# A change to a kernel

A Trainium2 kernel in raw Bass. Each change is traced through the code before it is run; then its result is given, and at the end why.

## The inputs

From the reference program:

~~~python
D_MODEL = 1024
BATCH = 1
SEQ = 256
DEPTH = 2
DEC_BATCH = 8
DEC_SEQ = 8
PAST_LEN = 2048
PAGE_SIZE = 128
A_HEADS = 8
A_DK = 128
A_DV = D_MODEL // A_HEADS
A_WIDTH_K = A_HEADS * A_DK
A_WIDTH_V = A_HEADS * A_DV
B_HEADS = 4
B_WIDTH = D_MODEL
B_DH = B_WIDTH // B_HEADS
QK_BLOCK = 4
N_QK_BLOCKS = B_WIDTH // QK_BLOCK
CONV_W = 4
CHUNK = 32
D_FF = 2816
N_EXPERTS = 8
TOP_K = 2
N_DENSE = (DEPTH + 1) // 2
N_MOE = DEPTH // 2
ALPHA = (2 * DEPTH) ** 0.25
BETA = (8 * DEPTH) ** -0.25
EPS = 1e-5
NEG = -1e30
TINY = 1e-30
IN_SIZES = (A_WIDTH_K, A_WIDTH_K, A_WIDTH_V, A_WIDTH_V, B_WIDTH, B_WIDTH, B_WIDTH, B_HEADS, B_HEADS, D_MODEL, D_MODEL)
N_IN = sum(IN_SIZES)
kernel_name = 'hgrn2_mlstm_gated_parallel_deepnorm_moe_step'
~~~

The reference program's inputs, by name, type and shape:

~~~text
x_prompt: float32 [1, 256, 1024]
x_sample: float32 [8, 8, 1024]
state_hgrn: float32 [2, 8, 8, 128, 128]
state_mlstm_c: float32 [2, 8, 4, 256, 256]
state_mlstm_n: float32 [2, 8, 4, 256]
state_mlstm_m: float32 [2, 8, 4]
state_conv: float32 [2, 8, 3, 1024]
w_in: float32 [2, 1024, 9224]
lb_param: float32 [2, 1024]
a_norm_g: float32 [2, 1024]
w_pa: float32 [2, 1024, 1024]
conv_w: float32 [2, 4, 1024]
conv_b: float32 [2, 1024]
w_q_blk: float32 [2, 256, 4, 4]
w_k_blk: float32 [2, 256, 4, 4]
b_ig: float32 [2, 4]
b_fg: float32 [2, 4]
b_norm_g: float32 [2, 1024]
w_pb: float32 [2, 1024, 1024]
w_o: float32 [2, 1024, 1024]
ln1_g: float32 [2, 1024]
ln1_b: float32 [2, 1024]
ln2_g: float32 [2, 1024]
ln2_b: float32 [2, 1024]
w_ff_gate: float32 [1, 1024, 2816]
w_ff_up: float32 [1, 1024, 2816]
w_ff_down: float32 [1, 2816, 1024]
w_router: float32 [1, 1024, 8]
b_router: float32 [1, 8]
w_ex_gate: float32 [1, 8, 1024, 2816]
w_ex_up: float32 [1, 8, 1024, 2816]
w_ex_down: float32 [1, 8, 2816, 1024]
~~~

## The kernel

This version passes the check below. Parts that the changes do not touch are left out, as marked.

~~~python
from contextlib import ExitStack
import concourse.bass as bass
from concourse import mybir
P = 128
D = 1024
KC = D // P
SEQ = 256
DB, DS = 8, 8
NS = DB * DS
T = SEQ + NS
TT = [(0, 128), (128, 128), (256, 64)]
DEPTH = 2
# ... lines 13 to 21 left out
UNIT = 2048
# ... lines 23 to 25 left out
MOE_SPLIT = 4
# ... lines 27 to 46 left out
NPAR = 24
LEVELS = 8
STRIP = 32
class Signals:
    def __init__(self, sem, table, tag):
        self.sem, self.table, self.tag, self.count = sem, table, tag, 0
    def done(self, *name):
        self.count += 1
        if name:
            self.table[(self.tag, *name)] = self.count
        return self.sem, 1
    def at(self, *name):
        key = (self.tag, *name)
        return self.sem, self.table[key] if "counted" in self.table else self.table.get(key, 1)
    def last(self):
        return self.sem, self.count
# ... lines 63 to 68 left out
        before = self.user.get(b)
# ... lines 70 to 76 left out
    for hf in range(2):
# ... lines 78 to 109 left out
        at = MIXER.index(("C", i, 0))
        out[at], out[at + 1] = at + 1, at
    for i in (2, 3):
        at = MIXER.index(("S", i, 0))
# ... lines 114 to 165 left out
def build(nc, I, O, table):
    ctx = ExitStack()
    with ctx:
# ... lines 169 to 172 left out
        arena = ctx.enter_context(nc.sbuf_tensor("arena", [P, arena_floats], F32))
# ... lines 174 to 177 left out
        def rounded(name, at, *dims, base=arena_at):
            n = 1
            for d in dims:
                n *= d
            v = nc.alloc_sbuf_tensor_at(name, [P, n], F32R, offset=base + 4 * at)[:, :]
            if len(dims) == 2:
                v = v.rearrange("p (a b) -> p a b", a=dims[0])
            return v
# ... lines 186 to 189 left out
        def view(at, *dims, rows=P, dt=F32, of=None):
            n = 1
            for d in dims:
                n *= d
            v = (arena if of is None else of)[0:rows, at:at + n]
            if dt is not F32:
                v = v.bitcast(dt)
            if len(dims) == 2:
                v = v.rearrange("p (a b) -> p a b", a=dims[0])
            elif len(dims) == 3:
                v = v.rearrange("p (a b c) -> p a b c", a=dims[0], b=dims[1])
            elif len(dims) == 4:
                v = v.rearrange("p (a b c d) -> p a b c d", a=dims[0], b=dims[1], c=dims[2])
            return v
# ... lines 204 to 206 left out
        xh = rounded("tokens_in_high", 0, KC, T)
        xl = rounded("tokens_in_rest", a_x1, KC, T)
        ring = [view(i * UNIT, UNIT, of=weights) for i in range(RING)]
        ring_rest = [rounded(f"mixer_rest{i}", i * UNIT, UNIT, base=weights_at) for i in range(RING)]
        par = view(place(KC * NPAR), KC, NPAR)
# ... lines 212 to 237 left out
        a_x = place(10240)
        a_kt = place(3072)
        a_v = place(3072)
        a_att = place(2048)
        a_g = place(2560)
        a_o = place(2560)
        a_vb = place(3072)
        a_row = place(6 * T)
        a_st = place(T + NS + DB)
        H = 4 * T
        fP = [view(a_u, 4, T), view(a_x, 4, T)]
        qA = [view(a_u + H, 4, T), view(a_x + H, 4, T)]
        kA = view(a_x + 2 * H, 4, T)
        R = view(a_x + 3 * H, 4, T)
        Qe = [view(a_x + 4 * H, 4, T), view(a_x + 5 * H, 4, T)]
        Ke = [view(a_x + 6 * H, 4, T), view(a_x + 7 * H, 4, T)]
        kTok = view(a_kt, 3, D)
        vTok = view(a_v, 3, D)
        attD = view(a_att, 2, 4, P)
        attX = view(a_att + 1024, 4, P)
        attC = view(a_att + 1024, 10, STRIP)
        blanks_att = [view(a_att, 1024), view(a_att + 1536, 512)]
        attS = view(a_att + 1536, HA, NS, rows=NS)
        gS = view(a_g, KC, T)
        oA = view(a_o, KC, T)
        stP = view(a_att + 1024, 4, P)
        qS = view(place(HA * NS), HA, NS)
        decA = view(place(HA * DB), HA, DB)
        kA4 = view(a_x, 2, D)
        vA4 = view(a_x + 2 * D, 2, D)
        interSA = view(a_x + 4 * D, 512)
        qzA = [view(a_x + 6 * H + i * D, 4 * 264) for i in range(2)]
        sqA = view(a_x + 2 * H, KC, T)
        eb = [view(5 * UNIT + i * (T + NS + DB), T + NS + DB, of=weights) for i in range(2)]
        rsA = view(a_x + 2 * H, KC, T)
        oAh = rounded("hgrn_out_high", a_vb, KC, T)
# ... lines 274 to 287 stand in the diff
        qI = view(a_kt + 2048, HA, NS)
        qn = view(a_kt + 2560, HA, NS)
        kB4 = view(a_x + 4 * H, DB, 256)
        vB4 = view(a_kt, DB, 256)
        qzB = [view(a_u + i * D, 4 * 264) for i in range(2)]
        interS = view(a_kt + 2560, 512)
        wW = [view(a_att + i * 448, 448) for i in range(2)]
        sW = [view(a_att + 896 + i * 448, 448) for i in range(2)]
# ... lines 296 to 302 left out
        nrow = view(a_x + 4 * H + 2 * D, P, rows=64)
        nrowP = view(a_x + 4 * H + 2 * D + P, P, rows=8)
        ring = ring + [view(a_row, UNIT)]
        ring_rest = ring_rest + [rounded("mixer_rest4", a_row, UNIT)]
        gaS = view(a_x, KC, T)
        decB = view(place(HB * DB), HB, DB)
        mout = view(place(DB + 1), DB + 1, rows=HB)
        rows = [view(a_row + i * T, T, rows=HB) for i in range(6)]
        bcr = view(a_st, T + NS + DB, rows=HB)
# ... lines 312 to 314 left out
        gbS = view(a_x + 2 * H, KC, T)
        yA = view(a_g, KC, T)
        merged = view(a_o, KC, T)
        hBh = rounded("mlstm_out_high", a_kt, KC, T)
        hBl = rounded("mlstm_out_rest", a_x + 6 * H, KC, T)
        mgh = rounded("merged_high", a_x, KC, T)
        mgl = rounded("merged_rest", a_o, KC, T)
        sqL = view(a_vb, KC, T)
        rstd = view(a_vb + KC * T, T)
        xsum = rstd
        ff_raw = [view(i * UNIT, UNIT, of=weights) for i in FIRST_FREE]
        ff_rest = [rounded(f"dense_rest{i}", i * UNIT, UNIT, base=weights_at) for i in FIRST_FREE]
# ... lines 327 to 340 left out
        rest = [rounded(f"unit_rest{i}", a, UNIT) for i, a in enumerate(split_at)]
# ... lines 342 to 349 left out
        at = [a_row]
# ... lines 351 to 395 left out
        pe_s = Signals(sem("tensor_steps"), table, "pe")
        ac_s = Signals(sem("scalar_steps"), table, "act")
        dv_s = Signals(sem("vector_steps"), table, "dve")
        po_s = Signals(sem("pool_steps"), table, "pool")
        ring_full = [sem(f"ring_full{i}") for i in range(RING + 1)]
        spread_rows = {n: sem(f"rows_spread_{n}") for n in ("kA", "vA", "kB", "vB")}
        load = {n: sem(f"load_{n}") for n in ("x", "par", "conv", "gates", "bias", "w4", "n0", "router", "norm", "x1", "x2")}
# ... lines 403 to 438 left out
        def of(*name):
            return bank[table.get(("bank", *name), 0)]
        def free(sig, *name):
            table[("freed", *name)] = sig.tag
            return sig.done("free", *name)
# ... lines 444 to 467 left out
        def _(pe):
# ... lines 469 to 476 left out
            def first_hidden():
                pe.wait_ge(ff_ul, 2)
                wh, wl = [[w.rearrange("p (k n) -> p k n", k=KC)[:, :, chunk(0)] for w in both] for both in (ff_high[0:2], ff_rest[0:2])]
# ... lines 480 to 491 left out
            def first_projections(l):
                wh, wl = [[w.rearrange("p (k n) -> p k n", k=KC)[:, :, chunk(m)] for m in range(2)]
# ... lines 494 to 498 left out
                else:
                    pe.wait_ge(*dv_s.at("unit rest", l, "f", 0, 0))
# ... lines 501 to 507 left out
                if l == 0:
                    pe.wait_ge(*dv_s.at("unit rest", 0, "f", 0, 0))
# ... lines 510 to 512 left out
                for k in range(KC):
                    pe.wait_ge(*dv_s.at("x rest", l, k))
# ... lines 515 to 519 left out
            def dense():
                first_hidden()
                for m in range(FC):
                    for g, signal in enumerate((ff_gate, ff_up)):
# ... lines 524 to 531 left out
                        wh, wl = [w.rearrange("p (k n) -> p k n", k=KC)[:, :, chunk(m % 2)]
                                  for w in (ff_high[u % FF_SPLIT], ff_rest[u % FF_RAW])]
                        for k in range(KC):
                            mm = turned_product(out, wh[:, k], wl[:, k], x1h[:, k, :], x1l[:, k, :], k == 0, k == KC - 1)
                        mm.then_inc(signal, 1)
                for u in range(FC, NDENSE):
# ... lines 538 to 542 left out
                    wh, wl = [w[:, 0:nf * 512].rearrange("p (f n) -> p f n", f=nf)
                              for w in (ff_high[u % FF_SPLIT], ff_rest[u % FF_RAW])]
                    for f in range(nf):
                        for c in range(4):
                            mm = turned_product(bank[4 * (1 - half) + c][:, 0:T], wh[:, f, chunk(c)], wl[:, f, chunk(c)],
# ... lines 548 to 552 left out
            def project(l, name, i, m, sh, sl, ready=None):
                part = m // 2
                wh, wl = [w.rearrange("p (k n) -> p k n", k=KC)[:, :, chunk(m % 2)] for w in split_at_home(l, name, i, part)]
                if m % 2 == 0:
                    pe.wait_ge(*dv_s.at("unit rest", l, name, i, part))
                out = claim(pe, "G", l, name, i, m)[:, 0:T]
                for k in range(KC):
                    if ready is not None and i == 0 and m == 0:
                        pe.wait_ge(*dv_s.at(ready, l, k // 2 if ready == "hB rest" else k))
                    mm = turned_product(out, wh[:, k], wl[:, k], sh[:, k, :], sl[:, k, :], k == 0, k == KC - 1)
                mm.then_inc(*pe_s.done("mm", l, name, i, m))
                if m % 2 == 1:
                    table[("pe", "unit", l, name, i, part)] = pe_s.count
            def project_rows(l, name, i, m):
                part, t = divmod(m, 3)
                t0, r = TT[t]
                wh, wl = [w.rearrange("p (k n) -> p k n", k=4) for w in split_at_home(l, name, i, part)]
                if t == 0:
# ... lines 571 to 579 stand in the diff
                    table[("pe", "unit", l, name, i, part)] = pe_s.count
            def level(l, hf, lv):
                if lv < 0:
                    a, b = kA, qA[hf]
# ... lines 584 to 605 left out
                else:
# ... lines 607 to 612 left out
                    for c in range(2 if lv <= 2 else 0):
                        for g in range(4):
                            j, o, s = g // 2 * 2 + c, SEQ + STRIP * c, SEQ + STRIP * (g % 2)
# ... lines 616 to 618 left out
            def key_rows(l, hf):
                pe.wait_ge(*dv_s.at("key end", l, hf))
                for t, (t0, r) in enumerate(TT):
                    out = claim(pe, "M", l, "kt", hf, t)
                    for j in range(4):
                        mm = nc.tensor.transpose(out[0:r, chunk(j)], Ke[0][:, j, t0:t0 + r], ident)
                    mm.then_inc(*pe_s.done("kt", l, hf, t))
# ... lines 626 to 632 stand in the diff
                                          start=True, stop=True)
                mm.then_inc(*pe_s.done("o", l, hf, 0))
                out = claim(pe, "L", l, "o", hf, 1)
                for j in range(4):
                    nc.tensor.matmul(out[:, chunk(j)], vTok[:, 0, chunk(4 * hf + j)], attX[:, j, :],
                                     start=True, stop=False)
                    mm = nc.tensor.matmul(out[:, chunk(j)], vTok[:, 1, chunk(4 * hf + j)], attD[:, 1, j, :],
# ... lines 640 to 643 left out
                for j in range(4):
                    h = 4 * hf + j
                    nc.tensor.matmul(out[:, chunk(j)], kTok[:, 0, chunk(h)], vTok[:, 0, chunk(h)], start=True, stop=False)
                    mm = nc.tensor.matmul(out[:, chunk(j)], kTok[:, 1, chunk(h)], vTok[:, 1, chunk(h)],
                                          start=False, stop=True)
                mm.then_inc(*pe_s.done("st", l, hf))
            def hgrn_states(l, u):
                if u == 0:
                    claim(pe, "I", l, "interA")
                    pe.wait_ge(*po_s.at("qzA", l))
# ... lines 654 to 709 left out
            def gates(l):
                pe.wait_ge(*dv_s.at("gates rest", l))
# ... lines 712 to 732 left out
            def gate_columns(l):
                pe.wait_ge(*ac_s.at("wst", l))
                out = claim(pe, "M", l, "col")
                for t, (t0, r) in enumerate(TT):
# ... lines 737 to 739 left out
            def mlstm_spread(l, h):
# ... lines 741 to 745 left out
                nc.tensor.matmul(out[:, 0:T + NS + DB], sel[:, h, :], bcr, start=True, stop=True)\
# ... lines 747 to 755 left out
            def mlstm_keys(l, h):
                for t, (t0, r) in enumerate(TT):
                    out = claim(pe, "L", l, "ktB", h, t)
                    for c in range(2):
                        mm = nc.tensor.transpose(out[0:r, chunk(c)], kB[:, 2 * h + c, t0:t0 + r], ident)
                    mm.then_inc(*pe_s.done("ktB", l, h, t))
            def mlstm_values(l, h):
# ... lines 763 to 769 stand in the diff
                    o = 256 * c
                    nc.tensor.matmul(out[:, o:o + 128], vB[:, 0, v], s[:, 0:128], start=True, stop=True)
                    nc.tensor.matmul(out[:, o + 128:o + 256], vB[:, 0, v], s[:, 128:256], start=True, stop=False)
                    mm = nc.tensor.matmul(out[:, o + 128:o + 256], vB[:, 1, v], s[:, 256:384], start=False, stop=True)
# ... lines 774 to 778 left out
                nc.tensor.matmul(out[:, 256:320], ones[0:NS, :], s[0:NS, 384:448], start=True, stop=False)
# ... lines 780 to 785 left out
                for c in range(2):
                    v = slice(h * 256 + c * P, h * 256 + (c + 1) * P)
                    mm = nc.tensor.matmul(nu[:, 2 * h + c, :], vB[0:NS, 2, v], s[0:NS, 384:448],
# ... lines 789 to 792 left out
                for c in range(2):
                    kc = slice(h * 256 + c * P, h * 256 + (c + 1) * P)
                    for t in range(2):
                        mm = nc.tensor.matmul(out[:, c * 256:(c + 1) * 256], kTB[:, t, kc],
                                              vB[:, t, h * 256:(h + 1) * 256], start=t == 0, stop=t == 1)
                mm.then_inc(*pe_s.done("cP", l, h))
                out = claim(pe, "M", l, "nn", h)
                for c in range(2):
# ... lines 801 to 803 left out
                    mm = nc.tensor.matmul(out[:, 8 * c:8 * c + 8], kTB[0:NS, 2, kc], seg[0:NS, :], start=True, stop=True)
                mm.then_inc(*pe_s.done("nn", l, h))
            def sampled_mlstm(l, b):
# ... lines 807 to 812 left out
                if b % 4 == 0:
                    pe.wait_ge(*po_s.at("qzB", l, b // 4))
# ... lines 815 to 821 left out
                if b == 0:
                    pe.wait_ge(spread_rows["kB"], 16 * HB * DB * (l + 1))
                    pe.wait_ge(spread_rows["vB"], 16 * HB * DB * (l + 1))
# ... lines 825 to 875 left out
            def experts(ps, first=False):
# ... lines 877 to 892 left out
                def columns(n, kind, tile, part):
# ... lines 894 to 903 left out
                    wh, wl = [w[n % MOE_SPLIT].rearrange("p (k n) -> p k n", k=ks) for w in (high, rest)]
# ... lines 905 to 910 left out
                def down(n, tile, part):
# ... lines 912 to 917 left out
                    wh, wl = [w[n % MOE_SPLIT].rearrange("p (f n) -> p f n", f=2) for w in (high, rest)]
# ... lines 919 to 990 left out
            pe.wait_ge(*po_s.at("ident"))
# ... lines 992 to 1001 left out
            def parameters():
                pe.wait_ge(load["par"], 16 * 9)
# ... lines 1004 to 1006 left out
                mm.then_inc(*pe_s.done("par"))
# ... lines 1008 to 1100 left out
        def _(act):
            def copy_out(l, dst, name, i, m, rows=P, cols=T, key=None):
                act.wait_ge(*pe_s.at("mm", l, name, i, m))
                nc.scalar.activation(dst, of(l, name, i, m)[0:rows, 0:cols], ACT.Copy)\
                    .then_inc(*free(ac_s, l, name, i, m))
                table[("act", "v", l, name, i, m)] = ac_s.count
            def unit_high(l, w):
# ... lines 1108 to 1119 left out
                nc.scalar.activation(split_at_home(l, *u)[0], place_, ACT.Copy).then_inc(*ac_s.done("unit high", l, *u))
# ... lines 1121 to 1127 left out
                take(l, name, i, m)
                next_high(l, name, i, m)
            def take(l, name, i, m):
                if name in TOKENS_STILL:
# ... lines 1132 to 1139 stand in the diff
                    copy_out(l, qA[i][:, m, :], name, i, m)
                elif name == "g":
                    copy_out(l, gS[:, 4 * i + m, :], name, i, m)
                elif name == "bu":
# ... lines 1144 to 1147 left out
                    nc.scalar.activation(U[:, c, UP:UP + SEQ], of(l, name, i, m)[:, 0:SEQ], ACT.Copy)\
                        .then_inc(*ac_s.done())
                    nc.scalar.activation(U[:, c, UP + SEQ:].rearrange("p (b u) -> p b u", b=DB)[:, :, UP:],
                                         of(l, name, i, m)[:, SEQ:T].rearrange("p (b u) -> p b u", b=DB), ACT.Copy)\
# ... lines 1152 to 1170 left out
            def decays(l, hf, lv):
                h, n = 1 << lv, T if lv <= 2 else SEQ
                if lv == 0:
                    act.wait_ge(*ac_s.at("log f", l, hf))
                    act.wait_ge(*po_s.at("R", l, hf))
# ... lines 1176 to 1185 left out
            def key_end(l, hf):
# ... lines 1187 to 1189 left out
                nc.scalar.activation(qS[:, 4 * hf:4 * hf + 4, :], fP[hf][:, :, SEQ:T], ACT.Exp).then_inc(*ac_s.done())
# ... lines 1191 to 1210 left out
            def dense_high(u):
# ... lines 1212 to 1215 left out
                nc.scalar.activation(ff_high[u % FF_SPLIT][:, 0:n], ff_raw[u % FF_RAW][:, 0:n], ACT.Copy).then_inc(ff_uh, 1)
            def hidden_high_d(m):
                act.wait_ge(ff_h, m + 1)
                nc.scalar.activation(hTh[:, m, :], hid_d[m % 2], ACT.Copy).then_inc(ff_hh, 1)
# ... lines 1220 to 1235 left out
            def expert_high(ps, n):
# ... lines 1237 to 1239 left out
                nc.scalar.activation(high[n % MOE_SPLIT], raw[n % MOE_RAW], ACT.Copy).then_inc(mo_high, 1)
            def experts(ps):
                def tokens_high(x):
                    act.wait_ge(mo_gath, NE * ps + x + 1)
                    for i in range(2):
                        nc.scalar.activation(xgh[x % 2][:, 4 * i:4 * i + 4, :],
                                             bank[5 + i].rearrange("p (k t) -> p k t", k=4), ACT.Copy).then_inc(mo_xh, 1)
                    nc.scalar.activation(gsl[x % 2], bank[7][:, T:T + 1], ACT.Copy)
                    nc.scalar.activation(selT[x % 2], bank[7][:, 0:T], ACT.Copy).then_inc(mo_st, 1)
# ... lines 1249 to 1258 left out
                def outputs_high(x):
                    if x > 0:
                        act.wait_ge(mo_sc, NE * NP * ps + NP * x)
                    for i in range(2):
                        nc.scalar.activation(ysh[:, 512 * i:512 * i + 512], bank[3 + i], ACT.Copy).then_inc(mo_yh, 1)
# ... lines 1264 to 1315 left out
            def parameters():
                act.wait_ge(*pe_s.at("par"))
                nc.scalar.activation(par, of(0, "par")[:, 0:KC * NPAR].rearrange("p (c n) -> p c n", c=KC), ACT.Copy)\
                    .then_inc(*free(ac_s, 0, "par"))
# ... lines 1320 to 1324 left out
            for l in range(DEPTH):
                for name in ("f", "q"):
                    for m in range(4):
# ... lines 1328 to 1331 left out
                        if name == "q" and m == 0:
                            act.wait_ge(*pe_s.at("n0", l))
                            nc.scalar.activation(n0T, of(l, "n0")[:, 0:64], ACT.Copy).then_inc(*free(ac_s, l, "n0"))
# ... lines 1335 to 1392 left out
                nc.scalar.activation(gwh, gw, ACT.Copy).then_inc(*ac_s.done("gates high", l))
# ... lines 1394 to 1418 left out
                nc.scalar.activation(interSA, of(l, "interA"), ACT.Copy).then_inc(*free(ac_s, l, "interA"))
# ... lines 1420 to 1428 left out
                for c in range(KC):
                    act.wait_ge(*pe_s.at("qB", l, c))
                    nc.scalar.activation(qB[:, c, :], of(l, "qB", c)[:, 0:T], ACT.Copy).then_inc(*free(ac_s, l, "qB", c))
# ... lines 1432 to 1440 left out
                nc.scalar.activation(colA[0:NS, 2, :], of(l, "col")[0:NS, 16:24], ACT.Copy).then_inc(*free(ac_s, l, "col"))
# ... lines 1442 to 1470 left out
                def roots():
# ... lines 1472 to 1479 left out
                    nc.scalar.activation(nrow, of(l, "nrow")[0:64, 0:P], ACT.Copy).then_inc(*ac_s.done())
                    nc.scalar.activation(nrowP, of(l, "nrow")[0:8, P:2 * P], ACT.Copy).then_inc(*free(ac_s, l, "nrow"))
                    table[("act", "nro", l)] = ac_s.count
                def hgrn_high(h):
                    act.wait_ge(*dv_s.at("oA", l, h))
                    if h == 0:
                        act.wait_ge(spread_rows["vB"], 16 * HB * DB * (l + 1))
                    nc.scalar.activation(oAh[:, h, :], oA[:, h, :], ACT.Copy).then_inc(*ac_s.done("oA high", l, h))
                def mlstm_high(h):
                    v = slice(2 * h, 2 * h + 2)
                    act.wait_ge(*dv_s.at("hBo", l, h))
                    nc.scalar.activation(hBh[:, v, :], hB[:, v, :], ACT.Copy).then_inc(*ac_s.done("hB high", l, h))
                open_gates = {"ga": gaS, "bo": boS, "gb": gbS}
                for name, i, part in TAIL:
                    if name == "C":
# ... lines 1495 to 1497 left out
                        if i == DB - 1:
                            act.wait_ge(*pe_s.at("interB", l, i))
                            nc.scalar.activation(interS, of(l, "interB"), ACT.Copy).then_inc(*free(ac_s, l, "interB"))
# ... lines 1501 to 1531 left out
                for k in range(KC):
                    act.wait_ge(*dv_s.at("merged", l, k))
                    nc.scalar.activation(mgh[:, k, :], merged[:, k, :], ACT.Copy).then_inc(*ac_s.done("merged high", l, k))
# ... lines 1535 to 1556 left out
        def _(dve):
# ... lines 1558 to 1562 left out
            def masks():
                dve.wait_ge(*po_s.at("iota"))
# ... lines 1565 to 1576 left out
                dve.wait_ge(*po_s.at("ident"))
# ... lines 1578 to 1595 left out
            def unit_rest(l, w):
                u = SPLIT[w]
                dve.wait_ge(*ac_s.at("unit high", l, *u))
                wh, wl = split_at_home(l, *u)
                nc.vector.tensor_tensor(wl, unit_at(l, *u)[0], wh, ALU.subtract).then_inc(*dv_s.done("unit rest", l, *u))
# ... lines 1601 to 1609 left out
            for t, (t0, r) in enumerate(TT):
                for i in range(2):
                    dve.wait_ge(*ac_s.at("xin high", t, i))
                    ins = nc.vector.tensor_tensor(xl[:, 4 * i:4 * i + 4, t0:t0 + r],
                                                  of(0, "xin", t, i).rearrange("p (c t) -> p c t", c=4)[:, :, 0:r],
                                                  xh[:, 4 * i:4 * i + 4, t0:t0 + r], ALU.subtract)
                    ins.then_inc(*free(dv_s, 0, "xin", t, i))
            for k in range(KC):
                table[("dve", "x rest", 0, k)] = dv_s.count
            unit_rest(0, 0)
            def lower_bounds_less_max():
                dve.wait_ge(*ac_s.at("par"))
                nc.vector.tensor_tensor(lbt, par[:, :, 0], par[:, :, 1], ALU.max).then_inc(*dv_s.done())
                settle()
                for i in range(DEPTH):
                    nc.vector.tensor_tensor(lbc[:, i, 0, :], par[:, :, i], lbt, ALU.subtract).then_inc(*dv_s.done("lb max"))
            def lower_bounds():
# ... lines 1627 to 1629 left out
                nc.vector.reciprocal(lbt, lbt).then_inc(*dv_s.done())
                settle()
                nc.vector.tensor_tensor(lbc[:, 1, 0, :], lbc[:, 1, 0, :], lbt, ALU.mult).then_inc(*dv_s.done())
                nc.vector.memset(lbc[:, 0, 0, :], 0.0).then_inc(*dv_s.done())
# ... lines 1634 to 1639 stand in the diff
                    h = 4 * hf + j
                    nc.vector.tensor_scalar(fP[hf][:, j, :], fP[hf][:, j, :], lbc[:, l, 1, h:h + 1], lbc[:, l, 0, h:h + 1],
                                            ALU.mult, ALU.add).then_inc(*dv_s.done())
                settle()
# ... lines 1644 to 1648 left out
            def operands(l, hf, lv):
                h, n = 1 << lv, T if lv <= 2 else SEQ
# ... lines 1651 to 1656 left out
            def update(l, hf, lv):
                h, n = 1 << lv, T if lv <= 2 else SEQ
# ... lines 1659 to 1667 left out
            def collect(l, hf, lv):
# ... lines 1669 to 1692 left out
                if lv == 4:
                    settle()
                    dve.wait_ge(*po_s.at("att", l))
# ... lines 1696 to 1837 left out
            def blanks(l):
# ... lines 1839 to 1841 left out
                nc.vector.memset(xtk[NS:P, 2, :], 0.0).then_inc(*dv_s.done())
                nc.vector.tensor_tensor(after_, causal, ident, ALU.subtract).then_inc(*dv_s.done())
            def vector_moe(l):
                dve.wait_ge(*po_s.at("moe"))
# ... lines 1846 to 1904 left out
            for l in range(DEPTH):
# ... lines 1906 to 1915 left out
                for hf in range(2):
                    settle()
                    for lv in range(LEVELS):
                        update(l, hf, lv)
                        operands(l, hf, lv)
                        if lv == 0:
                            if hf == 0:
                                unit_rest(l, 3 + HOMES)
                            else:
# ... lines 1925 to 1930 stand in the diff
                    nc.vector.tensor_tensor(Ke[0], Ke[0], kA, ALU.mult).then_inc(*dv_s.done("key end", l, hf))
                    dve.wait_ge(*ac_s.at("qS", l, hf))
                    q = qS[:, 4 * hf:4 * hf + 4, :]
                    nc.vector.tensor_tensor(q, q, qA[hf][:, :, SEQ:T], ALU.mult).then_inc(*dv_s.done("qS", l, hf))
# ... lines 1935 to 1945 left out
                nc.vector.tensor_tensor(gwl, gw, gwh, ALU.subtract).then_inc(*dv_s.done("gates rest", l))
# ... lines 1947 to 1974 left out
                Ml = rows[3][:, SEQ + DS - 1:T:DS]
                bl = rows[4][:, SEQ + DS - 1:T:DS]
# ... lines 1977 to 1980 left out
                nc.vector.tensor_tensor(mout[:, DB:DB + 1], rows[3][:, SEQ - 1:SEQ], rows[4][:, SEQ - 1:SEQ], ALU.add)\
# ... lines 1982 to 1985 left out
                nc.vector.tensor_tensor(bcr[:, T:T + NS].rearrange("p (b t) -> p b t", b=DB), m3,
                                        rows[3][:, SEQ:T].rearrange("p (b t) -> p b t", b=DB), ALU.subtract)\
                    .then_inc(*dv_s.done())
                nc.vector.tensor_tensor(bcr[:, T + NS:], m0r[:, l, :], Ml, ALU.subtract).then_inc(*dv_s.done())
                nc.vector.tensor_scalar(rows[5][:, 0:SEQ], rows[2][:, 0:SEQ], rows[3][:, SEQ - 1:SEQ], None, ALU.subtract)\
                    .then_inc(*dv_s.done())
                nc.vector.tensor_tensor(rows[5][:, SEQ:T].rearrange("p (b t) -> p b t", b=DB),
                                        rows[2][:, SEQ:T].rearrange("p (b t) -> p b t", b=DB),
# ... lines 1994 to 1996 left out
                def hgrn_state(u):
# ... lines 1998 to 2008 left out
                                if j < 3:
                                    ins.then_inc(*dv_s.done())
                            ins.then_inc(*free(dv_s, l, "dS", b, q))
# ... lines 2012 to 2017 stand in the diff
                        dve.wait_ge(*po_s.at("U", l))
                        dve.wait_ge(*pe_s.at("level", l, 1, 7))
                    for c in range(KC):
                        us = uS[:, c, SEQ:T].rearrange("p (b t) -> p b t", b=DB)
                        uw = U[:, c, UP + SEQ:].rearrange("p (b u) -> p b u", b=DB)[:, :, j:j + DS]
                        w = par[:, c, PAR["cw"] + 4 * l + j:PAR["cw"] + 4 * l + j + 1]
                        for dst, src in ((uS[:, c, 0:SEQ], U[:, c, j:j + SEQ]), (us, uw)):
# ... lines 2025 to 2033 left out
                    settle()
                nc.vector.tensor_copy(cvg[:, :, 0:UP], U[:, :, SEQ:SEQ + UP]).then_inc(*dv_s.done())
                nc.vector.tensor_copy(cvg[:, :, UP:27].rearrange("p c (b r) -> p c b r", b=DB),
# ... lines 2037 to 2042 stand in the diff
                    nc.vector.tensor_tensor(dst.rearrange("p c (n j) -> p c n j", n=32),
                                            w4.unsqueeze(2).broadcast_to([P, KC, 32, 4]),
                                            blk4.unsqueeze(1).unsqueeze(3).broadcast_to([P, KC, 32, 4]), ALU.mult)\
# ... lines 2046 to 2049 left out
                nc.vector.tensor_copy(oA[:, :, SEQ:T], of(l, "oS").rearrange("p (h t) -> p h t", h=HA))\
                    .then_inc(*free(dv_s, l, "oS"))
                table[("dve", "oS", l)] = dv_s.count
# ... lines 2053 to 2055 left out
                def head_weights(h):
# ... lines 2057 to 2063 left out
                    nc.vector.scalar_tensor_tensor(w[0:NS, 384:448], Mb[0:NS, 256:320], colA[0:NS, 2, h:h + 1], own8[0:NS, :],
                                                   ALU.subtract, ALU.max).then_inc(*free(dv_s, l, "spread", h, 0))
                    table[("dve", "w", l, h)] = dv_s.count
                    dve.wait_ge(*ac_s.at("eb", l, h))
                    q3 = qI[:, 2 * h:2 * h + 2, :]
                    nc.vector.tensor_tensor(q3, qB[:, 2 * h:2 * h + 2, SEQ:T],
                                            eb[h % 2][:, T:T + NS].unsqueeze(1).broadcast_to([P, 2, NS]), ALU.mult)\
                        .then_inc(*dv_s.done())
                    nc.vector.tensor_copy(decB[:, h, :], eb[h % 2][:, T + NS:]).then_inc(*dv_s.done())
# ... lines 2073 to 2094 left out
                def head_outputs(h):
# ... lines 2096 to 2105 left out
                    nc.vector.tensor_copy(rdS[:, h, :], rd[h % 2][:, SEQ:T]).then_inc(*dv_s.done())
# ... lines 2107 to 2135 left out
                def hgrn_rest(h):
                    dve.wait_ge(*ac_s.at("oA high", l, h))
                    nc.vector.tensor_tensor(oAl[:, h, :], oA[:, h, :], oAh[:, h, :], ALU.subtract)\
                        .then_inc(*dv_s.done("oA rest", l, h))
# ... lines 2140 to 2157 left out
                def mlstm_rest(h):
                    v = slice(2 * h, 2 * h + 2)
                    dve.wait_ge(*ac_s.at("hB high", l, h))
                    nc.vector.tensor_tensor(hBl[:, v, :], hB[:, v, :], hBh[:, v, :], ALU.subtract)\
                        .then_inc(*dv_s.done("hB rest", l, h))
# ... lines 2163 to 2212 left out
                def merged_rest(k):
                    dve.wait_ge(*ac_s.at("merged high", l, k))
                    nc.vector.tensor_tensor(mgl[:, k, :], merged[:, k, :], mgh[:, k, :], ALU.subtract)\
                        .then_inc(*dv_s.done("merged rest", l, k))
# ... lines 2217 to 2230 left out
                for i in range(2):
                    for m in range(4):
                        k = 4 * i + m
                        dve.wait_ge(*pe_s.at("mm", l, "wo", i, m))
                        if k == 0:
                            nc.vector.tensor_tensor(x1T[:, 0, :], xl[:, 0, :], xh[:, 0, :], ALU.add).then_inc(*dv_s.done())
# ... lines 2237 to 2250 left out
                if l % 2 == 0:
# ... lines 2252 to 2254 left out
                    for k in range(KC):
                        dve.wait_ge(*ac_s.at("x high 2", l, k))
                        nc.vector.scalar_tensor_tensor(xl[:, k, :], x1T[:, k, :], col("b2", l, k), xh[:, k, :],
                                                       ALU.add, ALU.subtract).then_inc(*dv_s.done("x rest", l + 1, k))
# ... lines 2259 to 2277 left out
        def _(pool):
# ... lines 2279 to 2282 left out
            nc.gpsimd.memset(ident, 0.0).then_inc(*po_s.done())
            nc.gpsimd.memset(ones, 1.0).then_inc(*po_s.done())
            nc.gpsimd.memset(eps, EPS).then_inc(*po_s.done())
            nc.gpsimd.memset(one_of, 0.0).then_inc(*po_s.done())
            nc.gpsimd.memset(keep, 1.0).then_inc(*po_s.done())
            nc.gpsimd.memset(drop, 0.0).then_inc(*po_s.done())
            pool.wait_ge(*po_s.last())
            nc.gpsimd.affine_select(out=ident, in_=ident, compare_op=ALU.not_equal, fill=1.0, base=0,
                                    pattern=[[-1, P]], channel_multiplier=1).then_inc(*po_s.done())
            nc.gpsimd.memset(one_of[:, 3:4], 1.0).then_inc(*po_s.done())
            for dst, v in ((keep, 0.0), (drop, NEG)):
                nc.gpsimd.memset(dst[:, 0:1], v).then_inc(*po_s.done())
                nc.gpsimd.memset(dst[:, SEQ:T:DS], v).then_inc(*po_s.done("ident"))
            nc.gpsimd.iota(rowI, pattern=[[0, P]], base=0, channel_multiplier=1).then_inc(*po_s.done())
            nc.gpsimd.iota(colI, pattern=[[1, P]], base=0, channel_multiplier=0).then_inc(*po_s.done("iota"))
            for l in range(DEPTH):
                if l > 0:
                    pool.wait_ge(*ac_s.at("x high 2", l - 1, KC - 1))
                else:
                    pool.wait_ge(*dv_s.at("x rest", 0, KC - 1))
                for t in (Qe[0], Qe[1], Ke[0], Ke[1]):
# ... lines 2304 to 2309 stand in the diff
                    nc.gpsimd.memset(R, 0.0).then_inc(*po_s.done("R", l, hf))
                    if hf == 0:
                        pool.wait_ge(*dv_s.at("qS", l, 0))
                        pool.wait_ge(*ac_s.at("scT"))
                        nc.gpsimd.memset(U[:, :, 0:UP], 0.0).then_inc(*po_s.done())
                        nc.gpsimd.tensor_copy(U[:, :, UP + SEQ:].rearrange("p c (b u) -> p c b u", b=DB)[:, :, :, 0:UP],
                                              scT[:, :, 24 * l:24 * l + 24].rearrange("p c (b r) -> p c b r", b=DB))\
                            .then_inc(*po_s.done("U", l))
                pool.wait_ge(*ac_s.at("kt", l, 1, 2))
                for i in range(2):
                    nc.gpsimd.memset(qzA[i][:, 0:D], 0.0).then_inc(*po_s.done())
                pool.wait_ge(*po_s.last())
                pool.wait_ge(*dv_s.at("qS", l, 1))
                for i in range(2):
# ... lines 2324 to 2329 stand in the diff
                    pool.wait_ge(*dv_s.at("newS", l, 2 * u + 1))
                    pool.dma_start(O["hgrn_sample"][l, 2 * u:2 * u + 2].rearrange("b h k v -> k b h v"),
                                   unit_at(l, "S", u)[0].rearrange("p (b h v) -> p b h v", b=2, h=HA))\
                        .then_inc(stored[f"S{u}"], 16)
# ... lines 2334 to 2340 left out
                for i in range(2):
                    nc.gpsimd.memset(qzB[i][:, 0:D], 0.0).then_inc(*po_s.done())
                    pool.wait_ge(*po_s.last())
                    nc.gpsimd.tensor_copy(apart(qzB[i]), qI[:, :, 32 * i:32 * i + 32].rearrange("p h (b t) -> p b h t", b=4))\
                        .then_inc(*po_s.done("qzB", l, i))
# ... lines 2346 to 2352 left out
            nc.gpsimd.memset(tri8, 1.0).then_inc(*po_s.done())
            pool.wait_ge(*po_s.last())
            nc.gpsimd.affine_select(out=tri8, in_=tri8, compare_op=ALU.is_gt, fill=0.0, base=0,
                                    pattern=[[1, NE], [-1, NE]], channel_multiplier=0).then_inc(*po_s.done("tri8"))
            nc.gpsimd.iota(iotaI, pattern=[[1, P]], base=0, channel_multiplier=0).then_inc(*po_s.done("moe"))
        @block.sync
        def _(sp):
# ... lines 2360 to 2424 left out
            sp.dma_start(e_x[0:NS, 2, :], I["x_sample"].rearrange("b t d -> (b t) d")).then_inc(load["x2"], 16)
            for i in range(RING):
                mixer_load(0, i)
            for name, src in (("lb", "lb_param"), ("an", "a_norm_g"), ("cb", "conv_b"), ("bn", "b_norm_g"),
                              ("g1", "ln1_g"), ("b1", "ln1_b"), ("g2", "ln2_g"), ("b2", "ln2_b")):
                sp.dma_start(e_par[PAR[name]:PAR[name] + 2, :], I[src]).then_inc(load["par"], 16)
            sp.dma_start(e_par[PAR["cw"]:PAR["cw"] + 8, :], I["conv_w"].rearrange("l j d -> (l j) d")).then_inc(load["par"], 16)
            sp.dma_start(e_conv, I["state_conv"].rearrange("l b r d -> (l b r) d")).then_inc(load["conv"], 16)
            for l in range(DEPTH):
# ... lines 2434 to 2441 left out
                for i in LOADS:
                    if l == 0 and i < RING:
                        continue
                    if MIXER[i] == ("g", 1, 1):
                        store_prompt(l, 0)
                    if MIXER[i] == ("S", 1, 0):
# ... lines 2448 to 2454 stand in the diff
                                    .then_inc(spread_rows["vB"], 16)
                        store_heads(l)
                    mixer_load(l, i)
# ... lines 2458 to 2499 left out
            sp.dma_start(O["y_sample"].rearrange("b t d -> (b t) d"), yrow[0:NS, 2, :]).then_inc(stored["y2"], 16)
# ... lines 2501 to 2528 left out
    table = {}
# ... lines 2530 to 2535 left out
~~~

## The check

Each version is built for the chip and then run in the instruction-level simulator with its race detector on. The run must end, and the outputs must be finite and agree with the reference within bounds. A version can fail by a data race, a semaphore race, a deadlock, NaN or inf, wrong values, a read of memory that it has not written, or a refusal by the build. The simulator fills memory that was never written with NaN and refuses most reads of bytes that still belong to an earlier tile.

## Change 1, to the kernel above

~~~diff
--- before.py
+++ after.py
@@ -274,14 +274,17 @@
         oAl = rounded("hgrn_out_rest", a_o, KC, T)
         mix_high = [rounded("mixer_high0", 4 * UNIT, UNIT, base=weights_at), rounded("mixer_high1", 5 * UNIT, UNIT, base=weights_at)]
         mix_high = mix_high + [rounded("mixer_high2", a_row + P, UNIT), rounded("mixer_high3", a_kt, UNIT), rounded("mixer_high4", a_att, UNIT)]
-        gwh = rounded("gates_high", a_att, KC, 8)
-        gwl = rounded("gates_rest", a_att + 64, KC, 8)
+        gwh = rounded("gates_high", a_x + 4608, KC, 8)
+        gwl = rounded("gates_rest", a_x + 4608 + 64, KC, 8)
         U = view(a_u, KC, UW)
         uS = view(a_x + 4 * H, KC, T)
         qB = view(a_x, KC, T)
         kB = view(a_x + 2 * H, KC, T)
         hB = view(a_x + 6 * H, KC, T)
         vB = view(a_vb, 3, D)
+        x_both = {"v": rounded("sampled_tokens", a_vb, KC, P), "bv": rounded("sampled_tokens_kept", a_att, KC, P)}
+        v_low = {("v", i): vB[0:NS, 2, 0:512] for i in range(2)}
+        v_low |= {("bv", i): kTok[0:NS, 0, 512 * i:512 * i + 512] for i in range(2)}
         kTB = view(a_u, 3, D)
         bdq = view(a_kt, KC, P)
         bdk = view(a_kt + 1024, KC, P)
@@ -571,9 +574,16 @@
                     pe.wait_ge(*dv_s.at("unit rest", l, name, i, part))
                 if part == 0:
                     claim(pe, "G" if t < 2 else "S", l, name, i, 3 + t)
-                out = of(l, name, i, 3 + t)[0:r, :]
+                if t == 2:
+                    pe.wait_ge(*po_s.at("both", l, name))
+                out = of(l, name, i, 3 + t)
                 for j in range(4):
                     k = 4 * part + j
+                    if t == 2:
+                        both = x_both[name][:, k, :]
+                        nc.tensor.matmul(out, both, wh[:, j], start=k == 0, stop=False)
+                        mm = nc.tensor.matmul(out, both, wl[:, j], start=False, stop=k == KC - 1)
+                        continue
                     mm = split_product(out, xh[:, k, t0:t0 + r], xl[:, k, t0:t0 + r], wh[:, j], wl[:, j], k == 0, k == KC - 1)
                 mm.then_inc(*pe_s.done("mm", l, name, i, m))
                 if t == 2:
@@ -626,7 +636,7 @@
             def prompt_heads(l, hf):
                 pe.wait_ge(*dv_s.at("att", l, hf))
                 pe.wait_ge(*ac_s.at("cross", l, hf))
-                pe.wait_ge(*ac_s.at("v", l, "v", hf, 5))
+                pe.wait_ge(*dv_s.at("values", l, "v", hf))
                 out = claim(pe, "L", l, "o", hf, 0)
                 for j in range(4):
                     mm = nc.tensor.matmul(out[:, chunk(j)], vTok[:, 0, chunk(4 * hf + j)], attD[:, 0, j, :],
@@ -763,7 +773,7 @@
                 s = sW[h % 2]
                 pe.wait_ge(*dv_s.at("sw", l, h))
                 pe.wait_ge(*dv_s.at("qn", l, h))
-                pe.wait_ge(*ac_s.at("v", l, "bv", 1, 5))
+                pe.wait_ge(*dv_s.at("values", l, "bv", 1))
                 out = claim(pe, "G", l, "num", h)
                 for c in range(2):
                     v = slice(h * 256 + c * P, h * 256 + (c + 1) * P)
@@ -1132,8 +1142,14 @@
                     if m < 3:
                         act.wait_ge(*pe_s.at("mm", l, name, i, m))
                         return
-                    r = TT[m - 3][1]
-                    copy_out(l, (vTok if name == "v" else vB)[0:r, m - 3, 512 * i:512 * i + 512], name, i, m, r, 512)
+                    if m < 5:
+                        copy_out(l, (vTok if name == "v" else vB)[:, m - 3, 512 * i:512 * i + 512], name, i, m, P, 512)
+                        return
+                    act.wait_ge(*pe_s.at("mm", l, name, i, m))
+                    if (name, i) == ("v", 1):
+                        act.wait_ge(*dv_s.at("values", l, "v", 0))
+                    nc.scalar.activation(v_low[name, i], of(l, name, i, m)[NS:P, :], ACT.Copy)\
+                        .then_inc(*ac_s.done("v low", l, name, i))
                 elif name == "f":
                     copy_out(l, fP[i][:, m, :], name, i, m)
                 elif name == "q":
@@ -1634,6 +1650,12 @@
                 settle()
                 nc.vector.tensor_scalar(lbc[:, :, 1, :], lbc[:, :, 0, :], -1.0, 1.0, ALU.mult, ALU.add).then_inc(*dv_s.done())
                 settle()
+            def values(l, name, i):
+                dve.wait_ge(*ac_s.at("v low", l, name, i))
+                nc.vector.tensor_tensor((vTok if name == "v" else vB)[0:NS, 2, 512 * i:512 * i + 512],
+                                        of(l, name, i, 5)[0:NS, :], v_low[name, i], ALU.add)\
+                    .then_inc(*free(dv_s, l, name, i, 5))
+                table[("dve", "values", l, name, i)] = dv_s.count
             def prepare(l, hf):
                 dve.wait_ge(*ac_s.at("sigmoid", l, hf))
                 for j in range(4):
@@ -1925,6 +1947,8 @@
                                 rests(l, 0, given, 17)
                             given = 0
                         collect(l, hf, lv - 1)
+                        if lv == 4:
+                            values(l, "v", hf)
                         given = rests(l, hf, given, lv)
                         settle()
                     dve.wait_ge(*ac_s.at("exp end", l, hf))
@@ -2012,6 +2036,8 @@
                     for e in range(2):
                         table[("dve", "newS", l, 2 * u + e)] = dv_s.count
                 for j in range(CW):
+                    if j == 2:
+                        values(l, "bv", 0)
                     if j == 0:
                         hgrn_state(0)
                         dve.wait_ge(*ac_s.at("free", l, "bu", 1, 3))
@@ -2037,6 +2063,7 @@
                                       U[:, :, UP + SEQ:].rearrange("p c (b u) -> p c b u", b=DB)[:, :, :, DS:US])\
                     .then_inc(*dv_s.done("cvg", l))
                 settle()
+                values(l, "bv", 1)
                 dve.wait_ge(load["w4"], 32 * (l + 1))
                 dve.wait_ge(*pe_s.at("unit", l, "bv", 1, 1))
                 for dst, w4 in ((bdq, wq4), (bdk, wk4)):
@@ -2304,6 +2331,11 @@
                     nc.gpsimd.memset(t, 0.0).then_inc(*po_s.done())
                 for t in blanks_att:
                     nc.gpsimd.memset(t, 0.0).then_inc(*po_s.done("att", l))
+                if l == 0:
+                    pool.wait_ge(*pe_s.at("par"))
+                pool.wait_ge(*dv_s.at("x rest", l, KC - 1))
+                nc.gpsimd.tensor_copy(x_both["v"][:, :, 0:NS], xh[:, :, SEQ:T]).then_inc(*po_s.done())
+                nc.gpsimd.tensor_copy(x_both["v"][:, :, NS:P], xl[:, :, SEQ:T]).then_inc(*po_s.done("both", l, "v"))
                 for hf in range(2):
                     if hf == 1:
                         pool.wait_ge(*ac_s.at("exp end", l, 0))
@@ -2324,6 +2356,7 @@
                     nc.gpsimd.tensor_copy(apart(qzA[i]), qS[:, :, 32 * i:32 * i + 32].rearrange("p h (b t) -> p b h t", b=4))\
                         .then_inc(*po_s.done("qzA", l))
                 pool.wait_ge(*ac_s.at("st", l, 1))
+                nc.gpsimd.tensor_copy(x_both["bv"], x_both["v"]).then_inc(*po_s.done("both", l, "bv"))
                 spread("kA", kA4, kTok, l)
                 spread("vA", vA4, vTok, l)
                 for u in range(DB // 2):
@@ -2448,7 +2481,7 @@
                         store_prompt(l, 1)
                     if MIXER[i] == ("C", 1, 0):
                         sp.wait_ge(*pe_s.at("kB", l, KC - 1))
-                        sp.wait_ge(*ac_s.at("v", l, "bv", 1, 5))
+                        sp.wait_ge(*dv_s.at("values", l, "bv", 1))
                         for h in range(HB):
                             for b in range(DB):
                                 sp.dma_start(vB4[32 * h:32 * h + DS, b, :], vB[DS * b:DS * b + DS, 2, 256 * h:256 * h + 256])\
~~~

### Trace

1. Hunks in diff order.
- Layout: `gwh`/`gwl` move from `a_att` to `a_x + 4608`. New names are `x_both["v"]` at `a_vb` (1024 floats), `x_both["bv"]` at `a_att` (1024 floats), and `v_low` in `vB` tile 2 for "v" and in `kTok` tile 0 for "bv".
- `project_rows`: for t = 2, a wait on Pool "both" and two matmuls per k over 128 columns.
- `prompt_heads` and `mlstm_values`: the wait on ACT "v" 5 becomes DVE "values".
- `take`: m = 3, 4 are copied as before; m = 5 copies PSUM rows 64..127 to `v_low`.
- DVE: a new `values`, called at lv 4 of each hf, at j == 2 of the convolution, and before `bdq`.
- Pool: fills of both `x_both` buffers.
- Sync: the `vB` spread waits for "values".

2. Arithmetic. For t = 2 the stationary operand is `x_both[name][:, k, :]`, [128, 128], with columns 0..63 = xh and 64..127 = xl. The moving `wh[:, j]` and `wl[:, j]` are 512 wide, one bank. Rows 0..63 collect xh(wh+wl), and rows 64..127 collect xl(wh+wl). At k = 0 the first matmul has start=True and the second start=False. k = 3 ends part 0, and k = 4..7 continue without start. k = 7 stops on the second matmul. One start per group clears the bits once for all four quadrants. `mm` is the last matmul, so `mm.then_inc` is attached to a real producer. For t < 2, r = 128, so dropping `[0:r, :]` changes nothing. The sum of the halves is the product with the small low-low term added, so the values stay within the earlier accuracy.

3. Operand legality. ACT reads PSUM `[NS:P]` (start 64) and writes SBUF start 0, 64 channels each, both at quadrant starts. DVE takes one PSUM tensor and one SBUF tensor, all at partition 0. The Trainium skill's PSUM page allows VectorE one PSUM tensor input. Pool copies F32R SBUF to F32R SBUF and touches no PSUM. The fp32r matmul operands are declared through `rounded`, as the other operands are.

4. Who writes `x_both["v"]`, and from finished data? Pool waits for `dv "x rest", l, KC - 1`. DVE subtracted after the matching ACT high parts, so xh and xl columns SEQ:T are both complete. At l = 0 the extra `pe "par"` wait covers staging that is presumably at `a_vb`; the staging addresses are left out. At l = 1 Pool first waits for "x high 2", and "x rest" 1 comes after the normalisation that used `sqL`/`rstd`. PE waits for "both", whose `done` is on the second copy; a Pool counter wait covers the first copy too.

5. Does a `vB` write hit `x_both["v"]` while Pool still copies it? `x_both["v"]` is `vB[:, 0, :]`. ACT writes that tile at bv i = 0, m = 3, after `mm` 3. On PE, m = 2 (part 0, t = 2) comes first and waits for `po "both", l, "bv"`. So `mm` 3 implies that the Pool copy has landed. PE's reads for "v" lie earlier in the queue. Closed by the t == 2 wait in part 0.

6. Does `x_both["bv"]` hit `attD`? Pool copies after `ac "st", l, 1`. PE issues o 0, o 1 and then st, and MATMULs complete in order. ACT's st therefore follows all `attD` and `attX` reads. The former tenants `gwh`/`gwl` are gone from that address. The next tenant, `wW`, is written by DVE in `head_weights`. `values(l, "bv", 1)` stands earlier on DVE and depends on `mm` bv 1 5, the last reader of `x_both["bv"]`. `mix_high4` also lies at `a_att`; which units use it is in left-out lines.

7. `gwh`/`gwl` at `a_x + 4608..4736`. With H = 1280, `R` is 3840..5120, `interSA` ends at 4608, and `uS`/`Qe[0]` start at 5120. So they sit in the tail of `R`, and `sqA`, `kB` and `gbS` (2560..5120) come over them later. `R` is finished once the last key end is formed; DVE writes `gwl` after that loop. ACT's gates-high copy formerly needed `a_att` free, hence a point after the heads, past the uses of `R`. Its exact waits are left out. `sqA` and `kB` need oS or conv results, which come after the row work that consumed the gate products. No overlap in time appears.

8. `v_low` lifetimes. ("v", 0) and ("v", 1) share `vB[0:NS, 2, 0:512]`; ACT waits for `values v 0` before the second write. For bv, columns 0..511 and 512..1023 are distinct. `kTok` tile 0 is read by st matmuls, which precede bv because bv waits for Pool after st. The `kA` spread, going by its 8×8 sampled rows, concerns tile 2. `bdq` at `a_kt` is written after `values bv 1` in the same engine's program order, with no `settle()` between the two. `vB4` is loaded after sync's wait on the same signal.
One doubt stays: `mix_high3` is `a_kt`..`a_kt+2047`, and the code waits for `pe "unit", l, "bv", 1, 1` before writing `bdq`. That wait could mean a bv unit's high half lives at `a_kt`, which `v_low["bv", 0]` would overwrite. The home table is left out, so this cannot be decided here.

9. Signal substitution. `values` frees bank "S" through `free(dv_s, l, name, i, 5)`, so `("freed", ...)` says dve, and a later claim takes that tag. DVE reads after ACT's "v low", so the free follows both readers, and the two never share the bank at once. `prompt_heads` also needs `vTok` tiles 0 and 1 from ACT. DVE waited for "v low", a later ACT count than m = 3, 4, so that edge carries over; `mlstm_values` likewise. The `vA` spread follows st, which follows `values v 1`. The key `("act", "v", ..., 5)` is no longer recorded; every printed user was changed.

10. Deadlock. At hf = 0, lv 4, DVE waits for ACT "v low" v 0, hence PE `mm` v 0 5, hence unit rests by DVE and Pool "both". Pool issues "both" before "R" of hf 0 and needs only par and x rest, so it is early. Whether the v 0 units' rests all come before lv 4 depends on lines left out. For bv, Pool waits for st 1, so PE must place bv after `prompt_heads(l, 1)`. The convolution's waits (`free bu 1 3`, then `values bv 0` at j == 2) fit bv after bu, but the PE list is left out. ACT's wait for values v 0 before v 1 needs DVE to reach hf 0 lv 4, which needs no later ACT step in the printed lines.

11. Weighing. No printed line gives a wrong sum or an illegal operand. The riskiest new access is `v_low["bv", i]` in `kTok` tile 0. The old readers are closed by `pool.wait_ge(*ac_s.at("st", l, 1))` through PE's "both" wait. The open doubts are a weight half homed at `a_kt` or `a_att` (race or wrong values) and the hidden order of rests and projections (deadlock). The forecast is a pass, with moderate confidence.

Verdict before the run: it passes the check (chance of passing: 66 in 100).

### Result

The version failed with a data race.

~~~text
RaceCondition: Single-core race (core 0)
WRITE(mixer_high3_60) without proper synchronization with prior op READ(arena) which is DVE instruction #276, but this WRITE is only synchronized with DVE instructions through #275.
Prior Instruction I-24348 : DVE TensorTensor wait:S[scalar_steps]>=146 out=[dt.float32@arena_set+36688:[[40896, 64], [1, 512]]] in=[dt.float32@bank7_set:[[512, 64], [1, 512]], dt.float32@arena_set+21328:[[40896, 64], [1, 512]]] op=AluOpType.add  update:S[vector_steps]++1
Current Instruction I-19277 : ACT Activation wait:S[tensor_steps]>=91 out=[dt.float32r@mixer_high3_60_set:[[2048, 128], [1, 2048]]] in=[dt.float32@weights_set+6144:[[12288, 128], [1, 2048]], 0, 1, 0] func=ActivationFunctionType.Copy  update:S[scalar_steps]++1
~~~

## Trying a fix

Step 8 raised this overlap. DVE #276, I-24348, is a "bv" `values` add reading `v_low` at arena+21328; ACT I-19277 writes `mixer_high3` over it, ordered only through #275. The "bv" low half needs storage outside that home: its own `vB` destination, added in place, needs no new wait.

~~~diff
--- before.py
+++ after.py
@@ -285,5 +285,5 @@
         x_both = {"v": rounded("sampled_tokens", a_vb, KC, P), "bv": rounded("sampled_tokens_kept", a_att, KC, P)}
         v_low = {("v", i): vB[0:NS, 2, 0:512] for i in range(2)}
-        v_low |= {("bv", i): kTok[0:NS, 0, 512 * i:512 * i + 512] for i in range(2)}
+        v_low |= {("bv", i): vB[0:NS, 2, 512 * i:512 * i + 512] for i in range(2)}
         kTB = view(a_u, 3, D)
         bdq = view(a_kt, KC, P)
~~~

ACT now writes the low rows into the `vB` columns that it filled before the change, and DVE adds over the same addresses after "v low". The earlier `v_low["v", 1]` read is closed through `prompt_heads`, st and Pool "both". No space or count changes. The remaining risk is `x_both["bv"]` at `a_att` beside `mix_high4`, or the moved gate halves, which this first race may have hidden; a pass is somewhat more likely than not. Chance of passing: 70 in 100.

The patched version passed the check.

The run confirms that taking the "bv" low half out of `mixer_high3`'s home removes the race; it does not show that ordering the ACT copy after the add would have failed, nor which i raced, and the patched version was not run on a chip. The patch cures the fault with no wait added and gives up nothing of the change. "Step 8 raised this overlap" holds for the addresses; that step considered the opposite order of writes. The feared `a_att` and gate overlaps did not show.

## Why change 1 failed

The rule that decides is that a write into reused bytes must be ordered after the last read of them. It comes from the check's race detector. A chip would be exposed too: the Trainium skill's architecture page calls unsynchronised concurrent access by independent engines a real hazard, and weights could replace the low rows before the add. Before the change ACT copied "bv" rows from PSUM straight to `vB`, so no DVE add read "bv" rows at `a_kt`.

The trace in hindsight. Step 8 had the two names and the `pe_s.at("unit", l, "bv", 1, 1)` wait, but left the matter open. It considered only `v_low` overwriting weights, while the run showed weights written over `v_low`. Step 11 named this access as the riskiest and kept a weight half homed at `a_kt` as an open doubt; the `st` wait that it quoted covers the old readers, as it said, and not the new one. Its forecast of a pass was wrong.

The wait before `bdq` suggests a bv 1 unit homed at `a_kt`. Among the printed lines the only ACT wait on `values` is under `if (name, i) == ("v", 1)`, and unit copies that the change left alone cannot name the new signal. A unit copy after bv 0 had no evident order with the DVE add. An indirect order through PE was possible, but no printed line established it, and the message reports that the copy was ordered only through DVE #275.

The deadlock doubt in step 10 did not come about. The `x_both["bv"]` placement at `a_att` (step 6) and the gate halves in the tail of `R` (step 7) stay in the patched version, which passes.

To carry over. When a change puts a temporary in a region that also serves as a weight home, check the next writer of those bytes against the new reader's completion, as well as the earlier readers. A wait already guarding that region hints at which unit lives there.
